# A change to a kernel

A Trainium2 kernel in Tile. Each change is traced through the code before it is run; then its result is given, and at the end why.

## The inputs

From the reference program:

~~~python
D_MODEL = 2048
BATCH = 1
SEQ = 256
DEPTH = 1
ATTN_WIDTH = D_MODEL // 2
RWKV_WIDTH = D_MODEL - ATTN_WIDTH
ATTN_HEAD_DIM = 64
ATTN_HEADS = ATTN_WIDTH // (2 * ATTN_HEAD_DIM)
RWKV_HEAD_SIZE = 64
RWKV_HEADS = RWKV_WIDTH // RWKV_HEAD_SIZE
DECAY_LORA = 64
ICLR_LORA = 64
GATE_LORA = 160
D_FF = 5632
Q_BLOCK = 128
LN_EPS = 1e-5
ATTN_NORM_EPS = 1e-5
GN_EPS = 64e-5
ATTN_COLS = 3 * ATTN_WIDTH
RWKV_COLS = 3 * RWKV_WIDTH + DECAY_LORA + ICLR_LORA + GATE_LORA
IN_COLS = ATTN_COLS + RWKV_COLS
kernel_name = "hymba_diffattn_rwkv7_macaron_deepnorm"
~~~

The reference program's inputs, by name, type and shape:

~~~text
x: float32 [1, 256, 2048]
ffn1_w_gate: float32 [1, 2048, 5632]
ffn1_w_up: float32 [1, 2048, 5632]
ffn1_w_down: float32 [1, 5632, 2048]
ln1_g: float32 [1, 2048]
ln1_b: float32 [1, 2048]
w_in: float32 [1, 2048, 6432]
lambda_q1: float32 [1, 64]
lambda_k1: float32 [1, 64]
lambda_q2: float32 [1, 64]
lambda_k2: float32 [1, 64]
attn_norm_g: float32 [1, 128]
rwkv_mu: float32 [1, 3360]
rwkv_w0: float32 [1, 1024]
rwkv_w2: float32 [1, 64, 1024]
rwkv_a0: float32 [1, 1024]
rwkv_a2: float32 [1, 64, 1024]
rwkv_g2: float32 [1, 160, 1024]
rwkv_k_k: float32 [1, 1024]
rwkv_k_a: float32 [1, 1024]
rwkv_r_k: float32 [1, 16, 64]
rwkv_gn_g: float32 [1, 1024]
rwkv_gn_b: float32 [1, 1024]
w_out: float32 [1, 2048, 2048]
ln2_g: float32 [1, 2048]
ln2_b: float32 [1, 2048]
ffn2_w_gate: float32 [1, 2048, 5632]
ffn2_w_up: float32 [1, 2048, 5632]
ffn2_w_down: float32 [1, 5632, 2048]
ln3_g: float32 [1, 2048]
ln3_b: float32 [1, 2048]
~~~

## The kernel

This version passes the check below. Parts that the changes do not touch are left out, as marked.

~~~python
import math
from contextlib import ExitStack
import numpy as np
import concourse.bass as bass
import concourse.tile as tile
from concourse import mybir
from concourse.masks import make_identity
F32 = mybir.dt.float32
F32R = mybir.dt.float32r
AF = mybir.ActivationFunctionType
ALU = mybir.AluOpType
AX = mybir.AxisListType
P = 128
D = 2048
S = 256
DFF = 5632
NB = 512
AW = 1024
NH = 8
ALPHA = 2.0 ** 0.25
LN_EPS = 1e-5
ATTN_EPS = 1e-5
GN_EPS = 64e-5
LAMBDA_INIT = 0.8 - 0.6 * math.exp(-0.3 * 0)
LDEC = math.exp(-0.5)
SCALE = 64 ** -0.5
LAG = {"ffn": 4, "mix": 2}
NW = {"ffn": 7, "mix": 5}
NRAW = 3
NACC = {"ffn": 6, "mix": 3}
BANKS = {"tr": ("at", 2), "sm": ("sm", 2), "pr": ("pr", 1), "at": ("at", 2)}
BG = 1.6
AT = 0.5
def build(tc, A, out):
    nc = tc.nc
    ctx = ExitStack()
    cp = ctx.enter_context(tc.tile_pool(name="cp", bufs=1))
    sp = ctx.enter_context(tc.tile_pool(name="sp", bufs=2))
    hp = ctx.enter_context(tc.tile_pool(name="hp", bufs=1))
    xp = ctx.enter_context(tc.tile_pool(name="xp", bufs=1))
    wp = ctx.enter_context(tc.tile_pool(name="wp", bufs=1))
    dp = ctx.enter_context(tc.tile_pool(name="dp", bufs=1, space=bass.MemoryType.DRAM))
    pa = ctx.enter_context(tc.tile_pool(name="pa", bufs=1, space=bass.MemoryType.PSUM))
    hp.tile([P, 4 * (S + 2)], F32, tag="H3", name="h3")
    HT = {"lw": "H0", "T1": "H1", "T2": "H2", "k": "H4"}
    uid = [0]
    def nm(s):
        uid[0] += 1
        return f"{s}_{uid[0]}"
    V, SC, G, T = nc.vector, nc.scalar, nc.gpsimd, nc.tensor
    ident = cp.tile([P, P], F32, tag="ident", name="ident")
    make_identity(nc, ident)
    neghalf = cp.tile([P, 1], F32, tag="neghalf", name="neghalf")
    V.memset(neghalf, -0.5)
    xs = [dp.tile([P, D], F32, tag=f"xs{t}", name=f"xs{t}") for t in range(2)]
# ... lines 56 to 58 left out
    def fill(n=1):
        for f in late[:n]:
            f()
        del late[:n]
    def transpose_split(src, tt, q, store, on_dve=False, put_off=False):
        tr = tr_bank[-1](True)
        for j in range(4):
            T.transpose(tr[:, j, :], src[:, j * P:(j + 1) * P], ident)
        split(tr, store, tt, q, on_dve, put_off)
    def split(src, store, tt, q, on_dve=False, put_off=False):
        hi = xp.tile([P, 4, P], F32R, tag=f"xh{tt}{q}", name=nm("xh"))
        lo = xp.tile([P, 4, P], F32R, tag=f"xl{tt}{q}", name=nm("xl"))
        (V.tensor_copy if on_dve else SC.copy)(out=hi, in_=src)
        late.append(lambda: V.tensor_tensor(out=lo, in0=src, in1=hi.bitcast(F32), op=ALU.subtract))
        if not put_off:
            fill(len(late))
        store[(tt, q)] = (hi, lo)
    def x_lhs(tt, k):
        hi, lo = xT[(tt, k // 4)]
        return hi[:, k % 4, :], lo[:, k % 4, :]
    class Stream:
        def __init__(self):
            self.pend = []
            self.tail = []
            self.roles = None
            self.behind = []
            self.acc = {}
            self.bg = []
            self.credit = {}
            self.hooks = {}
            self.step = 0
            self.slot = 0
        def phase(self, name, pool, banks=None):
            assert not self.pend
            self.name, self.pool, self.banks, self.slot, self.rot = name, pool, banks, 0, 0
            self.buffers(NW[name], LAG[name])
        def buffers(self, nw, lag):
            self.nw, self.lag = nw, lag
            self.slot = self.slot % nw
        def bank(self, i=None):
            if i is None:
                i = self.rot
                self.rot = (i + 1) % NACC[self.name]
            return (pa if i < 3 else self.banks).tile([P, NB], F32, tag=f"acc{i}", name=nm("acc"))
        def load(self, src, r0, c0, w=NB, g=2, n=2):
            pool, tag, bufs = (self.pool, "r4", 4) if n == 4 else (wp, "raw", NRAW)
            raw = pool.tile([P, n, NB], F32, tag=tag, name=nm("raw"), bufs=bufs)
            for k in range(0, n, g):
                self.loaded = nc.sync.dma_start(out=raw[:, k:k + g, :w], in_=src[(r0 + k) * P:(r0 + k + g) * P, c0:c0 + w].rearrange("(k p) n -> p k n", p=P)).ins
            return raw
        def halves(self, raw, w=NB, g=2):
            i = self.slot
            self.slot = (i + 1) % self.nw
            pool = wp if i < NW["mix"] else self.pool
            wh, wl = (pool.tile([P, 2, NB], F32R, tag=f"{t}{i}", name=nm(t)) for t in ("wh", "wl"))
            for k in range(0, 2, g):
                c = slice(k, k + g)
                SC.copy(out=wh[:, c, :w], in_=raw[:, c, :w])
                after = self.behind.pop(0) if self.behind else None
                with tc.issue_after(after) if after is not None else ExitStack():
                    self.cut = V.tensor_tensor(out=wl[:, c, :w], in0=raw[:, c, :w], in1=wh[:, c, :w].bitcast(F32), op=ALU.subtract).ins
            return wh, wl
        def product(self, acc, lhs, wh, wl, first, last, w=NB):
            a = acc[:, :w]
            for j in range(2):
                hi, lo = lhs(j)
                T.matmul(a, hi, wh[:, j, :w], start=first and j == 0, stop=False, skip_group_check=True)
                T.matmul(a, hi, wl[:, j, :w], start=False, stop=False, skip_group_check=True)
                i = T.matmul(a, lo, wh[:, j, :w], start=False, stop=last and j == 1, skip_group_check=True)
            return i.ins
        def mm(self, st, tt):
            blk, ki, wh, wl = st
            ks = blk["ks"]
            if ki == 0:
                self.acc[tt] = self.bank()
            last = ki + 2 == len(ks)
            self.product(self.acc[tt], lambda j: blk["lhs"](tt, ks[ki + j][1]), wh, wl, ki == 0, last, blk["w"])
            if last:
                blk["done"](tt, self.acc[tt])
        def block(self, src, c0, w, ks, lhs, done):
            blk = dict(ks=ks, w=w, lhs=lhs, done=done)
            for ki in range(0, len(ks), 2):
                for f in self.hooks.get(self.step, ()):
                    f()
                self.step += 1
                g = 1 if self.step == 1 else 2
                raw = self.load(src, ks[ki][0], c0, w, g)
                st = (blk, ki) + self.halves(raw, w, g)
                if ki == 10:
                    self.mark = self.cut
                self.mm(st, 0)
                self.pend.append(st)
                while len(self.pend) > max(0, min(self.lag, self.step // 4 - 1)):
                    self.mm(self.pend.pop(0), 1)
                self.run_bg()
        def later(self, src, c0, ks, lhs, banks, done, first):
            def step(r, k):
                h = self.halves(self.load(src, r, c0))
                def use(t):
                    self.product(banks[t], lambda j: lhs(t, k + j), *h, first and k == ks[0][1], k == ks[-2][1])
                    if k == ks[-2][1]:
                        done(t, banks[t])
                return use
            self.tail = [lambda r=r, k=k: step(r, k) for r, k in ks[::2]]
        def put_off(self, src, c0, ks, lhs, done):
            i = self.rot
            self.later(src, c0, ks, lhs, [self.bank(), self.bank()], done, True)
            self.rot = (i + 2) % NACC["ffn"]
        def late(self, n):
            for i in range(n):
                use = self.tail.pop(0)()
                for t in range(2):
                    use(t)
        def two_blocks(self, cols, ks, x, comb, done, strict=False):
            assert not self.pend
            self.buffers(NW["ffn"], LAG["ffn"])
            (s0, c0), (s1, c1) = cols
            if self.roles is None:
                self.roles = [(self.rot + i) % NACC["ffn"] for i in range(6)]
            else:
                a, z, u, w, v, s = self.roles
                self.roles = [s, z, a, w, u, v]
            a, z, u, w = (self.bank(i) for i in self.roles[:4])
            row = ks[0][0]
            def own(src, k, c):
                return self.load(src, row + k, c, n=4)
            def minus(out, x, y):
                V.tensor_tensor(out=out, in0=x, in1=y, op=ALU.subtract)
            def seven(acc, lhs, raw, first=False, last=False):
                for i in range(2):
                    self.product(acc, lambda j: lhs(2 * i + j), *self.halves(raw[:, 2 * i:2 * i + 2]), first and i == 0, last and i == 1)
            def whole(t, k):
                return lambda j: x(t, k + j)
            n = len(self.tail) // 4
            with tc.issue_after(self.loaded) if strict else ExitStack():
                r11 = own(s0, 0, c0)
            seven(a, whole(0, 0), r11, True)
            SC.copy(out=u, in_=a)
            self.late(n)
            with tc.issue_after(self.loaded) if strict else ExitStack():
                r12 = own(s1, 0, c1)
            minus(r11, r12, r11)
            seven(z, comb(0), r11, True, True)
            s5 = self.pool.tile([P, NB], F32, tag="s5", name=nm("s5"))
            SC.copy(out=s5, in_=z)
            self.late(n)
            with tc.issue_after(self.loaded) if strict else ExitStack():
                r22 = own(s1, 4, c1)
            minus(r11, r22, r11)
            seven(u, comb(1), r11)
            SC.copy(out=w, in_=u)
            self.late(n)
            minus(r12, r22, r12)
            V.tensor_tensor(out=u, in0=u, in1=s5, op=ALU.add)
            self.late(len(self.tail))
            seven(w, comb(2), r12)
            v = self.bank(self.roles[4])
            V.tensor_tensor(out=v, in0=w, in1=s5, op=ALU.add)
            with tc.issue_after(self.loaded) if strict else ExitStack():
                r21 = own(s0, 4, c0)
            seven(a, whole(0, 4), r21)
            self.later(s0, c0, ks[8:], x, (a, w), lambda t, acc: done(0, t, acc), False)
            n = len(self.tail) // 4
            self.late(n)
            seven(u, comb(3), r22)
            self.late(n)
            minus(r11, r21, r11)
            seven(w, whole(1, 4), r11)
            self.late(len(self.tail))
            self.later(s1, c1, ks[8:], x, (u, v), lambda t, acc: done(1, t, acc), False)
        def flush(self, lag=0):
            uses = []
            while self.tail:
                uses.append(self.tail.pop(0)())
                uses[-1](0)
                if len(uses) > lag:
                    uses.pop(0)(1)
            for use in uses:
                use(1)
            self.rot, self.roles = (self.roles[5] if self.roles else self.rot), None
            while self.pend:
                self.mm(self.pend.pop(0), 1)
        def spawn(self, gen, rate):
            self.bg.append(gen)
            self.credit[gen] = [0.0, rate]
        def run_bg(self):
            for g in list(self.bg):
                c = self.credit[g]
                c[0] = min(c[0], 0.0) + c[1]
                while c[0] > 0 and g in self.bg:
                    try:
                        cost = next(g)
                    except StopIteration:
                        self.bg.remove(g)
                        break
                    if cost is None:
                        break
                    c[0] -= cost
        def advance(self, g):
            try:
                return next(g) is not None
            except StopIteration:
                self.bg.remove(g)
                return True
        def drain(self, gens):
            while any(g in self.bg for g in gens):
                if not any([self.advance(g) for g in gens if g in self.bg]):
                    assert any([self.advance(g) for g in self.bg if g not in gens])
    stream = Stream()
    KX = [(k, k) for k in range(16)]
    def ln_stats(tt, y, acc, st, n):
        V.tensor_tensor(out=y, in0=y, in1=acc, op=ALU.add)
        fill(tt)
        V.bn_stats(out=st[:, n, :], in_=y)
        fill(tt)
    def ln_tail(tt, y, st, gt, bt, last):
        mv = sp.tile([P, 2], F32, tag="mv", name=nm("mv"))
        V.bn_aggr(out=mv, in_=st)
        ve = sp.tile([P, 1], F32, tag="ve", name=nm("ve"))
        V.tensor_scalar(out=ve, in0=mv[:, 1:2], scalar1=LN_EPS, scalar2=None, op0=ALU.add)
        rs = sp.tile([P, 1], F32, tag="rs", name=nm("rs"))
        G.tensor_tensor(out=rs, in0=ve, in1=neghalf, op=ALU.pow)
        fill(tt)
        def center(q):
            V.scalar_tensor_tensor(out=y[q], in0=y[q], scalar=mv[:, 0:1], in1=gt[q], op0=ALU.subtract, op1=ALU.mult)
            fill(tt)
        center(0)
        center(1)
        for q in range(4):
            c = slice(q * NB, (q + 1) * NB)
            yq = y[q]
            i = V.scalar_tensor_tensor(out=yq, in0=yq, scalar=rs, in1=bt[q], op0=ALU.mult, op1=ALU.add)
            if q < 2:
                with tc.issue_after(i.ins):
                    center(q + 2)
            if last:
                nc.sync.dma_start(out=out[tt * P:(tt + 1) * P, c], in_=yq)
            else:
                transpose_split(yq, tt, q, xT, put_off=tt == 0)
                nc.scalar.dma_start(out=xs[tt][:, c], in_=yq)
        if tt == 0 and not last:
            stream.behind = [None] * 2 + [i.ins] * 5
    def load_gb(pool, g, b, tg, tb):
        gt = hp.tile([P, D], F32, tag=tg, name=nm("lng"))
        bt = pool.tile([P, D], F32, tag=tb, name=nm("lnb"))
        nc.gpsimd.dma_start(out=gt, in_=g.to_broadcast([P, D]))
        nc.gpsimd.dma_start(out=bt, in_=b.to_broadcast([P, D]))
        return [[t[:, q * NB:(q + 1) * NB] for q in range(4)] for t in (gt, bt)]
    def load_gb_over_x(g, b):
        gb = [[], []]
        for q in range(4):
            for i, (t, a) in enumerate((("xh", g), ("xl", b))):
                o = xp.tile([P, NB], F32, tag=f"{t}1{q}", name=nm("lngb"))
                nc.gpsimd.dma_start(out=o, in_=a[:, q * NB:(q + 1) * NB].to_broadcast([P, NB]))
                gb[i].append(o)
        return gb
    def ffn(fp, wg, wu, wd, lg, lb, res, last, extra=None):
        y = []
        st = [sp.tile([P, 4, 6], F32, tag=f"st{t}", name=nm("st"), bufs=1) for t in range(2)]
        gb = []
        sd = dp.tile([4, 2, P, 4, P], F32R, tag="sd", name=nm("sd"))
        j0 = 0
        S = {}
        def combinations(x, tmp, after=None):
            def add(out, x, y, op=ALU.add):
                x, y = (a if a.dtype == F32 else a.bitcast(F32) for a in (x, y))
                V.tensor_tensor(out=out, in0=x, in1=y, op=op)
            def cut(x, i):
                hi, lo = s_tiles(i)
                SC.copy(out=hi, in_=x)
                add(lo, x, hi, ALU.subtract)
            (h11, l11), (h12, l12), (h21, l21), (h22, l22) = (x[(t, q)] for t in range(2) for q in range(2))
            t0, t1, t2, t3 = tmp
            with tc.issue_after(after) if after is not None else ExitStack():
                add(t0, h21, l21)
                add(t1, h22, l22)
                add(t2, t0, t1)
                add(t1, h11, l11)
                add(t0, t1, t0, ALU.subtract)
                add(t1, t2, t1, ALU.subtract)
                add(t3, h12, l12)
                add(t3, t3, t1, ALU.subtract)
                for i, t in enumerate((t2, t1, t0, t3)):
                    cut(t, i)
        def s_tiles(i):
            n = ("s1h", "s1l", "s2h", "s2l", "xh10", "xl10", "s4h", "s4l")[2 * i:2 * i + 2]
            S[i] = [(xp if i == 2 else fp).tile([P, 4, P], F32R, tag=t, name=nm("s")) for t in n]
            return S[i]
        def comb(i):
            return lambda j: (S[i][0][:, j, :], S[i][1][:, j, :])
        def y_parts():
            t = fp.tile([P, 4, 4, P], F32, tag="y0", name=nm("xs"))
            return [t[:, i] for i in range(4)]
        def x_parts():
            return [xp.tile([P, 4, P], F32, tag=f"{t}0{q}", name=nm("xs")) for q in range(2) for t in ("xh", "xl")]
        for half, nj in enumerate((6, 5)):
            hT = {}
            sg = {}
            def gate_done(tt, acc):
                s = fp.tile([P, NB], F32, tag="sg", name=nm("sg"), bufs=2)
                SC.activation(out=s, in_=acc, func=AF.Silu)
                sg[tt] = s
            def up_done(tt, acc, j):
# ... lines 362 to 366 left out
                if j < 3:
                    if tt == 0:
                        hT[j] = hp.tile([P, 4, 4, P], F32R, tag=f"J{j}", name=nm("hh"))
                    hi, lo = hT[j][:, 2 * tt], hT[j][:, 2 * tt + 1]
                else:
                    n = 3 * tt + j - 3
                    o = 8 if n == 3 else 0
                    hl = hp.tile([P, o + 8 * P], F32R, tag=f"H{n}", name=nm("hh"))
                    hi, lo = [hl[:, o + c:o + c + NB].rearrange("p (a b) -> p a b", a=4) for c in (0, NB)]
                SC.copy(out=hi, in_=tr)
                V.tensor_tensor(out=lo, in0=tr, in1=hi.bitcast(F32), op=ALU.subtract)
                hT[(tt, j)] = (hi, lo)
            for j in range(nj):
                c0 = (j0 + j) * NB
                up = lambda tt, acc, j=j, f=up_done: f(tt, acc, j)
                if j0 + j == 0:
                    stream.buffers(NW["ffn"], NW["ffn"] - 1)
                    stream.block(wg, c0, NB, KX, x_lhs, gate_done)
                    combinations(xT, y_parts(), stream.mark)
                    for i in range(4):
                        for k in range(2):
                            nc.gpsimd.dma_start(out=sd[i, k], in_=S[i][k])
                    stream.flush()
                    stream.put_off(wu, c0, KX, x_lhs, up)
                else:
                    if half == 1 and j == 0:
                        for i in range(4):
                            for k, t in enumerate(s_tiles(i)):
                                nc.gpsimd.dma_start(out=t, in_=sd[i, k])
                    stream.two_blocks(((wg, c0), (wu, c0)), KX, x_lhs, comb, lambda i, tt, acc, f=(gate_done, up): f[i](tt, acc), j0 + j == 1)
            def h_lhs(tt, k, hT=hT):
                hi, lo = hT[(tt, k // 4)]
                return hi[:, k % 4, :], lo[:, k % 4, :]
            combinations(hT, (y_parts, x_parts)[half]())
            if half == 0:
                y.extend(fp.tile([P, D], F32, tag=f"y{t}", name=nm("y")) for t in range(2))
            if half == 0 and extra is not None:
                extra(hT[(0, 0)][0][:, 0, 0:1].bitcast(F32))
            def down_done(tt, acc, n, half=half, hT=hT, gb=gb):
                c = slice(n * NB, (n + 1) * NB)
                if half == 0:
                    rc = fp.tile([P, NB], F32, tag="sg", name=nm("rc"), bufs=2)
                    G.tensor_copy(out=rc[:, 0:1], in_=hT[(0, 0)][0][:, 0, 0:1].bitcast(F32))
                    nc.scalar.dma_start(out=rc, in_=res[tt][:, c])
                    V.scalar_tensor_tensor(out=y[tt][:, c], in0=rc, scalar=ALPHA, in1=acc, op0=ALU.mult, op1=ALU.add)
                else:
                    ln_stats(tt, y[tt][:, c], acc, st[tt], n)
                    if n == 3:
                        ln_tail(tt, [y[tt][:, i * NB:(i + 1) * NB] for i in range(4)], st[tt], gb[0], gb[1], last)
            ks = [(j0 * 4 + k, k) for k in range(nj * 4)]
            for n in (0, 2):
                stream.two_blocks(((wd, n * NB), (wd, (n + 1) * NB)), ks, h_lhs, comb, lambda i, tt, acc, n=n, f=down_done: f(tt, acc, n + i))
            if half == 1:
                gb.extend(load_gb_over_x(lg, lb))
                stream.flush(NW["ffn"] - 1)
            j0 += nj
    def mixer_consts(fp, after):
        sc = sp.tile([P, 1], F32, tag="sc", name="sc", bufs=1)
        with tc.issue_after(G.tensor_copy(out=sc, in_=after).ins):
            return mixer_tables(fp)
    def mixer_tables(fp):
        c = {}
        misc = fp.tile([P, 4 * NB], F32, tag="r4", name="misc", bufs=4)
        vr = misc[:96, 0:P]
        V.memset(vr, 0.0)
        def rows(r, ap):
            n = ap.shape[-1] // P
            nc.gpsimd.dma_start(out=vr[r:r + n, :], in_=ap.rearrange("(r c) -> r c", c=P))
        mu = A["rwkv_mu"][0]
        rows(0, mu[0:3072])
        for i, k in enumerate(("rwkv_w0", "rwkv_a0", "rwkv_k_k", "rwkv_k_a")):
            rows(24 + 8 * i, A[k][0])
        nc.gpsimd.dma_start(out=vr[56:64, :], in_=A["rwkv_r_k"][0].rearrange("(r e) n -> r (e n)", e=2))
        rows(64, A["rwkv_gn_g"][0])
        rows(72, A["rwkv_gn_b"][0])
        rows(80, mu[3072:3328])
        nc.gpsimd.dma_start(out=vr[82:83, 0:32], in_=mu[3328:3360].rearrange("(r c) -> r c", r=1))
        rows(83, A["attn_norm_g"][0])
        vt = tr_bank[-1]()
        T.transpose(vt[:, 0, :96], vr, ident[:96, :96])
        vB = cp.tile([P, 96], F32, tag="vB", name="vB")
        V.tensor_copy(out=vB, in_=vt[:, 0, :96])
        om = cp.tile([P, 83], F32, tag="om", name="om")
        V.tensor_scalar(out=om, in0=vB[:, 0:83], scalar1=-1.0, scalar2=1.0, op0=ALU.mult, op1=ALU.add)
        c["om"] = om
        ge = cp.tile([P, 1], F32, tag="ge", name="ge")
        V.memset(ge, GN_EPS)
        c["ge"] = ge
        ng = cp.tile([P, 1], F32, tag="ng", name="ng")
        V.tensor_scalar(out=ng, in0=vB[:, 83:84], scalar1=1.0 - LAMBDA_INIT, scalar2=None, op0=ALU.mult)
        for k in ("maskq", "bones", "dist", "smask"):
            a = A[k]
            c[k] = cp.tile(list(a.shape), F32, tag=k, name=k)
            nc.gpsimd.dma_start(out=c[k], in_=a)
        lq = misc[:, P:3 * P].rearrange("p (a b) -> p a b", a=4)
        for i, k in enumerate(("lambda_q1", "lambda_k1", "lambda_q2", "lambda_k2")):
            nc.gpsimd.dma_start(out=lq[:, i, :], in_=A[k].to_broadcast([P, 64]))
        lp = misc[:, 3 * P:4 * P].rearrange("p (a b) -> p a b", a=2)
        V.tensor_tensor(out=lp, in0=lq[:, 0:4:2, :], in1=lq[:, 1:4:2, :], op=ALU.mult)
        ls = cp.tile([P, 2], F32, tag="ls", name="ls")
        V.tensor_reduce(out=ls, in_=lp, axis=AX.X, op=ALU.add)
# ... lines 468 to 470 left out
    def mix(mp, pq, C):
        vB, om = C["vB"], C["om"]
        def bank(tag, shape=(P, NB)):
            return pq.tile(list(shape), F32, tag=BANKS[tag][0], name=nm(tag), bufs=BANKS[tag][1])
# ... lines 475 to 478 left out
        neglam = cp.tile([P, 1], F32, tag="neglam", name="neglam")
        le = cp.tile([P, 2], F32, tag="le", name="le")
        SC.activation(out=le, in_=C["ls"], func=AF.Exp)
        V.tensor_tensor(out=neglam, in0=le[:, 1:2], in1=le[:, 0:1], op=ALU.subtract)
        V.tensor_scalar(out=neglam, in0=neglam, scalar1=-LAMBDA_INIT, scalar2=None, op0=ALU.add)
        def chan_major(acc, tt, widths, dst):
            tot = sum(widths)
            tm = mp.tile([P, NB], F32, tag="tm", name=nm("tm"), bufs=2)
            SC.copy(out=tm[:, :tot], in_=acc[:, :tot])
            tr = bank("tr", (P, 4, P))
            o = 0
            for i, w in enumerate(widths):
                T.transpose(tr[:w, i, :], tm[:, o:o + w], ident)
                o += w
            dst(tr)
        def shift(praw, i, mi, dst, n=P):
            df = mp.tile([P, S], F32, tag="itmp", name=nm("df"))
            SC.activation(out=df[:n], in_=praw[:n, i, 0:S], func=AF.Copy, scale=vB[:n, mi:mi + 1])
            x1 = praw[:n, i, 1:S + 1]
            d = df[:n]
            if len(dst.shape) == 3:
                x1 = x1.rearrange("p (c t) -> p c t", c=4)
                d = d.rearrange("p (c t) -> p c t", c=4)
            V.scalar_tensor_tensor(out=dst, in0=x1, scalar=om[:n, mi:mi + 1], in1=d, op0=ALU.mult, op1=ALU.add)
        def lora_done(tt, acc):
            if tt == 0:
                pr = hp.tile([P, 4, S + 1], F32, tag="J1", name=nm("praw"))
                V.memset(pr[:, :, 0:1], 0.0)
                lora["raw"] = pr
            pr = lora["raw"]
            def dst(tr):
                c = slice(1 + tt * P, 1 + (tt + 1) * P)
                V.tensor_copy(out=pr[:, 0:2, c], in_=tr[:, 0:2, :])
                V.tensor_copy(out=pr[0:32, 2, c], in_=tr[0:32, 2, :])
            chan_major(acc, tt, [P, P, 32], dst)
            if tt == 1:
                tw = mp.tile([P, 2, S], F32, tag="tw", name="tw")
                g1 = mp.tile([P, S], F32, tag="gs1", name="gs1")
                g2 = mp.tile([P, S], F32, tag="gs2", name="gs2")
# ... lines 518 to 529 left out
        qq = hp.tile([P, 2, 4, S], F32, tag="J2", name="qq")
        Qt = mp.tile([P, 16 * S], F32, tag="Q", name="Q")
        Q = Qt.rearrange("p (a c e t) -> p a c e t", a=4, c=4, e=2)
        class Group:
            def __init__(self, g):
                self.AR = (hp, mp)[g].tile([P, 4, 4, 2, 64], F32, tag=("J0", "ARd")[g], name=nm("AR"))
                self.BK = mp.tile([P, 4, 4, 3, 64], F32, tag=("BKc", "BKd")[g], name=nm("BK"))
                self.vp = mp.tile([P, 4, 64 + S], F32, tag=("vv", "vvd")[g], name=nm("vv"))
                self.vv = self.vp[:, :, 64:]
                V.memset(self.vp[:, :, 0:64], 0.0)
                self.al, self.rh = self.AR[:, :, :, 0, :], self.AR[:, :, :, 1, :]
                self.be, self.ka, self.av = (self.BK[:, :, :, i, :] for i in range(3))
                self.tl = hp.tile([P, 4, S], F32, tag=HT["T2"], name=nm("tl")) if g == 0 else mp.tile([P, 4, S], F32, tag="tl", name=nm("tl"))
                self.cum = hp.tile([P, 4, S], F32, tag=HT["T1"], name=nm("cum")) if g == 0 else qq[:, 1]
        def rwkv_start(g, prev=None):
            gr = Group(g)
            st = {"prev": prev, "group": gr}
            if prev is not None:
                prev["next"] = st
            st["gen"] = rwkv_group(g, st)
            stream.spawn(st["gen"], BG)
            return st
        def rwkv_cols(g, st):
            gr = st["group"]
            def done(tt, acc, i):
                if tt == 0:
                    pr = hp.tile([P, 4, S + 1], F32, tag="J1" if g == 0 and i == 2 else "H3", name=nm("praw"))
                    V.memset(pr[:, :, 0:1], 0.0)
                    st["raw"] = pr
                pr = st["raw"]
                chan_major(acc, tt, [P] * 4, lambda tr: SC.copy(out=pr[:, :, 1 + tt * P:1 + (tt + 1) * P], in_=tr))
                if tt == 1:
                    for p in range(4):
                        d = (gr.rh[:, p], gr.ka[:, p], gr.vv[:, p, :])[i]
                        shift(pr, p, 8 * i + 4 * g + p, d)
                    st["rkv"[i]] = True
                    if i == 2:
                        st["gen2"] = rwkv_values(g, st)
                        stream.spawn(st["gen2"], BG)
            for i in (1, 0, 2):
                stream.block(w_in, R0 + i * AW + g * NB, NB, KX, x_lhs, lambda tt, acc, i=i: done(tt, acc, i))
        def col(i, g, p):
            k = 24 + 8 * i + 4 * g + p
            return vB[:, k:k + 1]
        def v4(t):
            return t.rearrange("p a (c t) -> p a c t", c=4)
        def t4(tag):
            return hp.tile([P, 4, S], F32, tag=HT[tag], name=nm(tag))
        def merge(x):
            return x.rearrange("p a c t -> p (a c) t")
        def rwkv_values(g, st):
            prev = st["prev"]
            while "rk" not in st or (prev is not None and "chain" not in prev):
                yield None
            vp, vv, rk = st["group"].vp, st["group"].vv, st["rk"]
            SV = hp.tile([P, 4, 4, 2, 64], F32, tag="J1", name=nm("SV"))
# ... lines 586 to 605 left out
        def rwkv_group(g, st):
# ... lines 607 to 610 left out
            nc.scalar.dma_start(out=wa[64:128, :], in_=A["rwkv_a2"][0, :, g * NB:(g + 1) * NB])
            while "tw" not in lora:
                yield None
            for hf in range(2):
                for k in range(2):
                    ps = bank("pr", (P, 2, S))
                    for i in range(2):
                        c0 = (2 * hf + i) * P
                        T.matmul(ps[:, i, :], wa[:, c0:c0 + P], lora["tw"][:, k, :], start=True, stop=True)
                    for i in range(2):
                        p = 2 * hf + i
                        o, x = (tl[:, p, :], ps[:, i, :]) if k == 0 else (av[:, p], ps[:, i, :].rearrange("p (c t) -> p c t", c=4))
                        SC.activation(out=o, in_=x, func=AF.Sigmoid, bias=col(k, g, p))
                    yield 0.6
            for p in range(4):
                V.tensor_tensor_scan(out=cum[:, p, :], data0=C["smask"], data1=tl[:, p, :], initial=0.0, op0=ALU.mult, op1=ALU.add)
            yield 1.3
            while "k" not in st:
                yield None
            for p in range(4):
# ... lines 631 to 656 left out
            PC = mp.tile([P, 4, 4], F32, tag="PC", name=nm("PC"), bufs=2)
            V.tensor_copy(out=PC, in_=cum[:, :, 63::64])
            V.tensor_tensor(out=merge(al)[:, :, 1:64], in0=merge(al)[:, :, 1:64], in1=merge(v4(cum))[:, :, 0:63], op=ALU.mult)
            yield 1.3
            while "r" not in st:
                yield None
            V.tensor_tensor(out=merge(rh), in0=merge(rh), in1=merge(v4(cum)), op=ALU.mult)
            yield 1.1
            while prev is not None and "chain" not in prev:
                yield None
            for p in range(4):
# ... lines 668 to 681 left out
            def transposed():
                if g == 0:
                    bt = [hp.tile([P, 8, 2, 64], F32, tag=HT[f"T{i + 1}"], name=nm("BT")) for i in range(2)]
                    bt = [bt[p // 2][:, 4 * (p % 2):4 * (p % 2) + 4] for p in range(4)]
                else:
                    bt = [xp.tile([P, 4, 2, 64], F32, tag=t, name=nm("BT")) for t in ("xh03", "xl03", "xh13", "xl13")]
# ... lines 688 to 697 left out
            dU = dp.tile([64, 32, 32], F32, tag="dU", name=nm("dU"))
            dY = dp.tile([64, 32, 32], F32, tag="dY", name=nm("dY"))
            dYT = dp.tile([32, 32, 32], F32, tag="dYT", name=nm("dYT"))
# ... lines 701 to 705 left out
            if g == 1:
                while "over" not in lora:
                    yield None
                yield from transposed()
            U = hp.tile([64, 32, 32], F32, tag=HT["T1"], name=nm("U"))
            nc.scalar.dma_start(out=U, in_=dU)
            Y = hp.tile([64, 32, 32], F32, tag=HT["T2"], name=nm("Y"))
# ... lines 713 to 715 left out
            for j in range(31, 0, -1):
                tmp = mp.tile([64, 256], F32, tag="Rs", name=nm("itmp"))
                tv = tmp[:, 0:j * (32 - j)].rearrange("p (a b) -> p a b", a=j)
                V.tensor_tensor(out=tv, in0=U[:, 0:j, j:j + 1].to_broadcast([64, j, 32 - j]),
                                in1=Y[:, j:j + 1, j:32].to_broadcast([64, j, 32 - j]), op=ALU.mult)
# ... lines 721 to 725 left out
            nc.scalar.dma_start(out=dYT, in_=U[0:32])
            while "values" not in st:
                yield None
            SV = st["SV"]
            TT = hp.tile([P, 16, 64], F32, tag=HT["lw"], name=nm("TT"))
# ... lines 731 to 733 left out
            YT = hp.tile([P, 16, 32], F32, tag=HT["T1"], name=nm("YT"))
            PT = hp.tile([P, 16, 32], F32, tag=HT["T2"], name=nm("PT"))
# ... lines 736 to 760 left out
            BT = st["bt"]
            st["cols"] = True
            Yc = be
            St = None
            halves = [slice(0, 64), slice(64, 128)]
            for c in range(4):
                ps = bank("sm", (P, 4, 64))
                for p in range(4):
                    for e in range(2):
                        k = halves[1 - e] if c == 0 else slice(0, P)
                        T.matmul(ps[halves[e], p, :], Q[k, p, c, e, 0:64], SV[k, p, c, e, :], start=True, stop=True)
                Rs = mp.tile([P, 4, 64], F32, tag="Rs", name=nm("Rs"))
                V.tensor_copy(out=Rs, in_=ps)
                yield 0.6
                ps = bank("sm", (P, 4, 64))
                for p in range(4):
                    for e in range(2):
                        r = halves[e]
                        T.matmul(ps[r, p, :], TT[r, 4 * p + c, :], Rs[r, p, :], start=True, stop=True)
                V.tensor_copy(out=SV[0:64, :, c, 0, :], in_=ps[0:64])
                SC.copy(out=SV[64:128, :, c, 1, :], in_=ps[64:128])
                yield 0.6
                if c < 3:
                    ps = bank("sm", (P, 4, 64))
                    for p in range(4):
                        for e in range(2):
                            T.matmul(ps[halves[e], p, :], BT[p][:, c, e, :], SV[:, p, c, e, :], start=True, stop=True)
                    Sn = mp.tile([P, 4, 64], F32, tag="St", name=nm("St"), bufs=2)
                    pcb = PC[:, :, c:c + 1].to_broadcast([P, 4, 64])
                    src = ps
                    if c > 0:
                        V.tensor_tensor(out=Sn, in0=ps, in1=St, op=ALU.add)
                        src = Sn
                    for e in range(2):
                        r = halves[e]
# ... lines 796 to 815 left out
            gt = (hp, mp)[g].tile([P, 2, NB], F32, tag=("J0", "ARd")[g], name=nm("g2"))
# ... lines 817 to 849 left out
            o = (hp, mp)[g].tile([P, 4, S], F32, tag=("H3", "vvd")[g], name=nm("og"))
# ... lines 851 to 863 left out
        def attn_cols(g):
            st = {"q": qq[:, g],
                  "k": hp.tile([P, 4, S], F32, tag=HT["k"], name=nm("k"))}
            vj = hp.tile([P, 2, NB], F32, tag="H5", name=nm("v"))
            vt = [vj[:, t] for t in range(2)]
            st["v"] = vt
            def vdone(tt, acc):
                SC.copy(out=vt[tt], in_=acc)
            def qkdone(tt, acc, n):
                chan_major(acc, tt, [P] * 4, lambda tr: SC.copy(out=st[n][:, :, tt * P:(tt + 1) * P], in_=tr))
                if n == "q" and tt == 1:
                    st["left"] = 2
                    st["gens"] = [attn_heads(g, st, (i, i + 2)) for i in range(2)]
                    for x in st["gens"]:
                        stream.spawn(x, AT)
# ... lines 879 to 882 left out
        def attn_heads(g, st, heads):
            q, k, vt = st["q"], st["k"], st["v"]
            W = 3 * P
            spans = [slice(0, P), slice(P, W)]
            for h in heads:
                slope = 2.0 ** (-8.0 * (4 * g + h + 1) / NH)
                s = mp.tile([P, 2, W], F32, tag="s", name=nm("s"), bufs=2)
                mx = mp.tile([P, 2, 2], F32, tag="mx", name=nm("mx"), bufs=2)
                sm = mp.tile([P, 2, 2], F32, tag="ssum", name=nm("ssum"), bufs=2)
                rr = mp.tile([P, 2, 2], F32, tag="rr", name=nm("rr"), bufs=2)
# ... lines 893 to 918 left out
                pT = mp.tile([P, 3, P], F32, tag="pT", name=nm("pT"))
# ... lines 920 to 926 left out
                ot = mp.tile([P, 2, P], F32, tag="ot", name=nm("ot"), bufs=2)
                ss = mp.tile([P, 2, 2], F32, tag="ss", name=nm("ss"), bufs=2)
                vr = mp.tile([P, 2, 2], F32, tag="vr", name=nm("vr"), bufs=2)
                fl = mp.tile([P, 2, 2], F32, tag="fl", name=nm("fl"), bufs=2)
                rs = mp.tile([P, 2, 2], F32, tag="ars", name=nm("ars"), bufs=2)
# ... lines 932 to 956 left out
        def gens(*sts):
            return [g for st in sts for g in [st.get("gen"), st.get("gen2")] + st.get("gens", []) if g is not None]
# ... lines 959 to 969 left out
        def ready(q):
            stream.drain(gens((a1, a2, r1, r2)[q]))
            for tt in range(2):
                split(res[q][:, :, tt * P:(tt + 1) * P], oT, tt, q)
        def o_lhs(tt, k):
            hi, lo = oT[(tt, k // 4)]
            return hi[:, k % 4, :], lo[:, k % 4, :]
        st = [sp.tile([P, 4, 6], F32, tag=f"st{t}", name=nm("st"), bufs=1) for t in range(2)]
        gb = []
        parts = [(0, 2), (1,), (3,)]
        rot = [0]
        def mix_bank(spare=False):
            rot[0] += 1
            return bank(("sm", "at")[rot[0] % 2], (P, 4, P))
        tr_bank.append(mix_bank)
        def o_done(tt, acc, n, i):
            c = slice(n * NB, (n + 1) * NB)
            if i == 0:
                rc = mp.tile([P, NB], F32, tag="tm", name=nm("rc"), bufs=2)
                nc.scalar.dma_start(out=rc, in_=xs[tt][:, c])
                V.scalar_tensor_tensor(out=y[tt][n], in0=rc, scalar=ALPHA, in1=acc, op0=ALU.mult, op1=ALU.add)
            elif i < len(parts) - 1:
                V.tensor_tensor(out=y[tt][n], in0=y[tt][n], in1=acc, op=ALU.add)
            else:
                ln_stats(tt, y[tt][n], acc, st[tt], n)
                if n == 3:
                    ln_tail(tt, y[tt], st[tt], gb[0], gb[1], False)
        for i, qs in enumerate(parts):
            for q in qs:
                ready(q)
            if i == 0:
                yt = [hp.tile([P, 4, NB], F32, tag="J0", name=nm("y")), mp.tile([P, 4, NB], F32, tag="BKc", name=nm("y"))]
# ... lines 1002 to 1007 left out
    def ffn_bank(pool):
        n = [0, 0]
        def bank(spare=False):
            n[0] += 1
            if spare and n[0] % 3:
                i = (stream.rot + n[0] % 3) % NACC["ffn"]
                if stream.roles is not None:
                    free = [stream.roles[k] for k in (5, 1, 0, 3)]
                    n[1] += 1
                    i = free[n[1] % 4]
                return (pa if i < 3 else pool).tile([P, 4, P], F32, tag=f"acc{i}", name=nm("tr"))
            return pool.tile([P, 4, P], F32, tag="tr", name=nm("tr"), bufs=2)
        return bank
    with tc.tile_pool(name="fp1", bufs=1) as fp, tc.tile_pool(name="pt1", bufs=1, space=bass.MemoryType.PSUM) as pt:
        tr_bank.append(ffn_bank(pt))
        stream.phase("ffn", fp, pt)
        xc = [fp.tile([P, D], F32, tag=f"y{tt}", name=nm("xc")) for tt in range(2)]
        def load_x(tt, q):
            c = slice(q * NB, (q + 1) * NB)
            nc.sync.dma_start(out=xc[tt][:, c], in_=A["x"][0, tt * P:(tt + 1) * P, c])
            transpose_split(xc[tt][:, c], tt, q, xT, tt == 0 and q < 2)
# ... lines 1029 to 1031 left out
        C = {}
# ... lines 1033 to 1035 left out
    with tc.tile_pool(name="mp", bufs=1) as mp, tc.tile_pool(name="pq", bufs=1, space=bass.MemoryType.PSUM) as pq:
# ... lines 1037 to 1039 left out
    with tc.tile_pool(name="fp2", bufs=1) as fp, tc.tile_pool(name="pt2", bufs=1, space=bass.MemoryType.PSUM) as pt:
# ... lines 1041 to 1045 left out
_INS = ["x", "ffn1_w_gate", "ffn1_w_up", "ffn1_w_down", "ln1_g", "ln1_b", "w_in", "lambda_q1", "lambda_k1",
# ... lines 1047 to 1049 left out
def constants():
    i = np.arange(P)
    s, t = i[:, None] % 64, i[None, :] % 64
    maskq = np.where(i[None, :] < 64, s < t, s <= t).astype(np.float32)
    bones = (i[:, None] // 64 == i[None, :] // 64).astype(np.float32)
    m = np.concatenate([np.arange(P), np.arange(S) - P])
    dist = (i[:, None] - m[None, :]).astype(np.float32)
    dist = np.where(dist >= 0, dist, np.float32(1e36)).astype(np.float32)
    smask = np.broadcast_to((np.arange(S) % 64 != 0).astype(np.float32), (P, S))
    return {"maskq": maskq, "bones": bones, "dist": dist, "smask": np.ascontiguousarray(smask)}
def kernel(**inputs):
# ... lines 1061 to 1066 left out
    for n, a in data.items():
        a = np.ascontiguousarray(a)
        arrays[f"in_{n}_dram"] = a
        args[n] = nc.dram_tensor(f"in_{n}_dram", a.shape, mybir.dt.from_np(a.dtype), kind="ExternalInput").ap()
    out = nc.dram_tensor("out_0_dram", (1, S, D), F32, kind="ExternalOutput").ap()
# ... lines 1072 to 1076 left out
~~~

## The check

Each version is built for the chip and then run in the instruction-level simulator with its race detector on. The run must end, and the outputs must be finite and agree with the reference within bounds. A version can fail by a data race, a semaphore race, a deadlock, NaN or inf, wrong values, a read of memory that it has not written, or a refusal by the build. The simulator fills memory that was never written with NaN and refuses most reads of bytes that still belong to an earlier tile. Tile gives a tile its slot at its first write; tiles of one tag take their slots in the order in which the code first writes them, while other ready work may be reordered; a deadlock over slots is found when the kernel is built. The race detector takes semaphore waits and drains, with what follows from them, as order. Queue order serves between TensorE's matmuls and transposes, except in the row-tile case below; on another engine it does not order a compute instruction's write after an earlier compute instruction's read, whatever the distance. It also counts as data races, when nothing orders them, two engines on one PSUM bank and 32-partition quadrant, reads included; two matmuls from different row tiles of one tiling mode into one bank and quadrant; and two Pool instructions in which different Q7 cores both read or both write the same 16 partitions, the cores being counted from each operand's start partition. A wait on an engine's compute instruction covers its earlier compute instructions. Most reads of SBUF or PSUM bytes last written under another tensor's name are refused, padding included.

## Change 1, to the kernel above

~~~diff
--- before.py
+++ after.py
@@ -169,9 +169,9 @@
                 use = self.tail.pop(0)()
                 for t in range(2):
                     use(t)
-        def two_blocks(self, cols, ks, x, comb, done, strict=False):
+        def two_blocks(self, cols, ks, x, comb, done, strict=False, extra=None):
             assert not self.pend
-            self.buffers(NW["ffn"], LAG["ffn"])
+            self.buffers(NW["ffn"] - (extra is not None), LAG["ffn"])
             (s0, c0), (s1, c1) = cols
             if self.roles is None:
                 self.roles = [(self.rot + i) % NACC["ffn"] for i in range(6)]
@@ -180,30 +180,41 @@
                 self.roles = [s, z, a, w, u, v]
             a, z, u, w = (self.bank(i) for i in self.roles[:4])
             row = ks[0][0]
-            def own(src, k, c):
-                return self.load(src, row + k, c, n=4)
+            done_rows = 8
+            if extra is not None:
+                done_rows = 12
+                more = dict(zip(("11", "12", "22", "21"), extra()))
+            def own(src, k, c, name):
+                r = [self.load(src, row + k, c, n=4)]
+                if extra is not None:
+                    t = more[name]
+                    self.loaded = nc.sync.dma_start(out=t, in_=src[(row + 8 + k // 2) * P:(row + 10 + k // 2) * P, c:c + NB].rearrange("(k p) n -> p k n", p=P)).ins
+                    r.append(t)
+                return r
             def minus(out, x, y):
-                V.tensor_tensor(out=out, in0=x, in1=y, op=ALU.subtract)
+                for o, a, b in zip(out, x, y):
+                    V.tensor_tensor(out=o, in0=a, in1=b, op=ALU.subtract)
             def seven(acc, lhs, raw, first=False, last=False):
-                for i in range(2):
-                    self.product(acc, lambda j: lhs(2 * i + j), *self.halves(raw[:, 2 * i:2 * i + 2]), first and i == 0, last and i == 1)
+                parts = [raw[0][:, 0:2], raw[0][:, 2:4]] + raw[1:]
+                for i, r in enumerate(parts):
+                    self.product(acc, lambda j: lhs(2 * i + j), *self.halves(r), first and i == 0, last and i + 1 == len(parts))
             def whole(t, k):
-                return lambda j: x(t, k + j)
+                return lambda j: x(t, k + j if j < 4 else 4 + k // 2 + j)
             n = len(self.tail) // 4
             with tc.issue_after(self.loaded) if strict else ExitStack():
-                r11 = own(s0, 0, c0)
+                r11 = own(s0, 0, c0, "11")
             seven(a, whole(0, 0), r11, True)
             SC.copy(out=u, in_=a)
             self.late(n)
             with tc.issue_after(self.loaded) if strict else ExitStack():
-                r12 = own(s1, 0, c1)
+                r12 = own(s1, 0, c1, "12")
             minus(r11, r12, r11)
             seven(z, comb(0), r11, True, True)
             s5 = self.pool.tile([P, NB], F32, tag="s5", name=nm("s5"))
             SC.copy(out=s5, in_=z)
             self.late(n)
             with tc.issue_after(self.loaded) if strict else ExitStack():
-                r22 = own(s1, 4, c1)
+                r22 = own(s1, 4, c1, "22")
             minus(r11, r22, r11)
             seven(u, comb(1), r11)
             SC.copy(out=w, in_=u)
@@ -215,9 +226,9 @@
             v = self.bank(self.roles[4])
             V.tensor_tensor(out=v, in0=w, in1=s5, op=ALU.add)
             with tc.issue_after(self.loaded) if strict else ExitStack():
-                r21 = own(s0, 4, c0)
+                r21 = own(s0, 4, c0, "21")
             seven(a, whole(0, 4), r21)
-            self.later(s0, c0, ks[8:], x, (a, w), lambda t, acc: done(0, t, acc), False)
+            self.later(s0, c0, ks[done_rows:], x, (a, w), lambda t, acc: done(0, t, acc), False)
             n = len(self.tail) // 4
             self.late(n)
             seven(u, comb(3), r22)
@@ -225,7 +236,7 @@
             minus(r11, r21, r11)
             seven(w, whole(1, 4), r11)
             self.late(len(self.tail))
-            self.later(s1, c1, ks[8:], x, (u, v), lambda t, acc: done(1, t, acc), False)
+            self.later(s1, c1, ks[done_rows:], x, (u, v), lambda t, acc: done(1, t, acc), False)
         def flush(self, lag=0):
             uses = []
             while self.tail:
@@ -319,12 +330,12 @@
         sd = dp.tile([4, 2, P, 4, P], F32R, tag="sd", name=nm("sd"))
         j0 = 0
         S = {}
-        def combinations(x, tmp, after=None):
+        def combinations(x, tmp, after=None, own=None):
             def add(out, x, y, op=ALU.add):
                 x, y = (a if a.dtype == F32 else a.bitcast(F32) for a in (x, y))
                 V.tensor_tensor(out=out, in0=x, in1=y, op=op)
             def cut(x, i):
-                hi, lo = s_tiles(i)
+                hi, lo = (own or s_tiles)(i)
                 SC.copy(out=hi, in_=x)
                 add(lo, x, hi, ALU.subtract)
             (h11, l11), (h12, l12), (h21, l21), (h22, l22) = (x[(t, q)] for t in range(2) for q in range(2))
@@ -345,12 +356,25 @@
             S[i] = [(xp if i == 2 else fp).tile([P, 4, P], F32R, tag=t, name=nm("s")) for t in n]
             return S[i]
         def comb(i):
-            return lambda j: (S[i][0][:, j, :], S[i][1][:, j, :])
+            return lambda j: tuple(s[:, j, :] for s in S[i]) if j < 4 else tuple(s[:, j - 4, :] for s in S[4 + i])
         def y_parts():
             t = fp.tile([P, 4, 4, P], F32, tag="y0", name=nm("xs"))
             return [t[:, i] for i in range(4)]
         def x_parts():
             return [xp.tile([P, 4, P], F32, tag=f"{t}0{q}", name=nm("xs")) for q in range(2) for t in ("xh", "xl")]
+        def half_tiles(x):
+            u = fp.tile([P, 8, 2, P], F32R, tag="y1", name=nm("s"))
+            t = fp.tile([P, 4, 2, P], F32, tag="y0", name=nm("xs"))
+            def own(i):
+                S[4 + i] = [u[:, 2 * i], u[:, 2 * i + 1]]
+                return S[4 + i]
+            combinations({(a, q): [h[:, 2 * q:2 * q + 2] for h in x[(a, 2)]] for a in range(2) for q in range(2)},
+                         [t[:, i] for i in range(4)], None, own)
+        def more_raws():
+            r = [fp.tile([P, 2, NB], F32, tag=f"{n}6", name=nm("raw")) for n in ("wh", "wl")]
+            t = fp.tile([P, 4, NB], F32, tag="y0", name=nm("raw"))
+            return r + [t[:, 0:2], t[:, 2:4]]
+        ys = [dp.tile([P, D], F32, tag=f"ys{t}", name=nm("ys")) for t in range(2)]
         for half, nj in enumerate((6, 5)):
             hT = {}
             sg = {}
@@ -393,13 +417,17 @@
                         for i in range(4):
                             for k, t in enumerate(s_tiles(i)):
                                 nc.gpsimd.dma_start(out=t, in_=sd[i, k])
+                    if half == 1 and j == 1:
+                        y.extend(fp.tile([P, D], F32, tag=f"y{t}", name=nm("y")) for t in range(2))
+                        for t in range(2):
+                            nc.gpsimd.dma_start(out=y[t], in_=ys[t])
                     stream.two_blocks(((wg, c0), (wu, c0)), KX, x_lhs, comb, lambda i, tt, acc, f=(gate_done, up): f[i](tt, acc), j0 + j == 1)
             def h_lhs(tt, k, hT=hT):
                 hi, lo = hT[(tt, k // 4)]
                 return hi[:, k % 4, :], lo[:, k % 4, :]
             combinations(hT, (y_parts, x_parts)[half]())
             if half == 0:
-                y.extend(fp.tile([P, D], F32, tag=f"y{t}", name=nm("y")) for t in range(2))
+                half_tiles(hT)
             if half == 0 and extra is not None:
                 extra(hT[(0, 0)][0][:, 0, 0:1].bitcast(F32))
             def down_done(tt, acc, n, half=half, hT=hT, gb=gb):
@@ -408,14 +436,16 @@
                     rc = fp.tile([P, NB], F32, tag="sg", name=nm("rc"), bufs=2)
                     G.tensor_copy(out=rc[:, 0:1], in_=hT[(0, 0)][0][:, 0, 0:1].bitcast(F32))
                     nc.scalar.dma_start(out=rc, in_=res[tt][:, c])
-                    V.scalar_tensor_tensor(out=y[tt][:, c], in0=rc, scalar=ALPHA, in1=acc, op0=ALU.mult, op1=ALU.add)
+                    V.scalar_tensor_tensor(out=rc, in0=rc, scalar=ALPHA, in1=acc, op0=ALU.mult, op1=ALU.add)
+                    nc.scalar.dma_start(out=ys[tt][:, c], in_=rc)
                 else:
                     ln_stats(tt, y[tt][:, c], acc, st[tt], n)
                     if n == 3:
                         ln_tail(tt, [y[tt][:, i * NB:(i + 1) * NB] for i in range(4)], st[tt], gb[0], gb[1], last)
             ks = [(j0 * 4 + k, k) for k in range(nj * 4)]
             for n in (0, 2):
-                stream.two_blocks(((wd, n * NB), (wd, (n + 1) * NB)), ks, h_lhs, comb, lambda i, tt, acc, n=n, f=down_done: f(tt, acc, n + i))
+                stream.two_blocks(((wd, n * NB), (wd, (n + 1) * NB)), ks, h_lhs, comb, lambda i, tt, acc, n=n, f=down_done: f(tt, acc, n + i),
+                                  extra=more_raws if half == 0 else None)
             if half == 1:
                 gb.extend(load_gb_over_x(lg, lb))
                 stream.flush(NW["ffn"] - 1)
~~~

### Trace

1. The diff, hunk by hunk.
- `two_blocks` gains `extra`; with it, `self.buffers` takes 6 weight slots instead of 7.
- `own` returns a list: the four-row raw (tag `r4`) plus, with `extra`, a two-row raw loaded by DMA into tiles from `more_raws`. `minus`, `seven` and `whole` follow the list form. `done_rows` becomes 12.
- Both `later` calls start at `ks[done_rows:]`.
- `combinations` takes an `own` allocator.
- `comb` serves j of 4 and above from `S[4 + i]`. `half_tiles` uses tags `y1` and `y0`; `more_raws` uses `wh6`, `wl6` and `y0`; `ys` are two DRAM tiles.
- `y` is allocated at half 1, j 1, and read from `ys`. Half 0 calls `half_tiles`.
- `down_done` of half 0 writes its sum into `rc` and stores it to `ys`.
- The down-projection calls pass `extra=more_raws` for half 0.

2. Row indices. The contraction side q=0 used rows 0 to 3 and q=1 rows 4 to 7. For `own(src, 0, ...)` the added rows are `row + 8 + 0` to 9; for k=4 they are `row + 10` to 11. `whole` gives `4 + k // 2 + j`: for k=0, j=4,5 that is 8, 9; for k=4 it is 10, 11. Both agree with the DMA rows.

3. Left factors. `half_tiles` hands `h[:, 2 * q:2 * q + 2]` of `x[(a, 2)]`, which is k tiles 8, 9 for q=0 and 10, 11 for q=1. `comb(i)` at j=4, 5 reads `S[4 + i]` at 0, 1. In `seven`, i runs 0, 1, 2 and `lhs(2 * i + j)` covers 0 to 5. The lambda is called inside `product` before i changes, so late binding does no harm. `last and i + 1 == len(parts)` marks the third part; without `extra` there are two parts and it equals the old condition.

4. Algebra. The four sums in `combinations` and the differences in `minus` are linear in each k slice. Applying them to an extra slice pair with the same pairing of r11, r12, r22, r21 keeps the seven products valid. `zip(("11", "12", "22", "21"), extra())` only names buffers, so it cannot mix up the data: `src`, `k` and `c` come from the call itself.

5. Tail lengths. In half 0, ks has 24 entries; `ks[12:]` has 12, so 6 steps. At the next call `n = 6 // 4 = 1`: three calls of `late(1)`, then the remaining 3. For the s0 tail: 1, 1, then 4. `k == ks[-2][1]` is evaluated on the slice, k=22, so `done` is called once per token tile. No step is lost.

6. Is `hT[(a, 2)]` ready at `half_tiles`? The last gate/up call leaves only j=5's up product in the tail. j=2 was finished long before, so the operands exist. Rows 20 to 23 need j=5, whose `up_done` runs inside the first down call at `self.late(len(self.tail))`, before `self.later` over s0. Lines of `up_done` are left out, but the visible `hT[(tt, j)] = (hi, lo)` is enough here.

7. Tags `wh6` and `wl6`. `halves` makes tag `f"{t}{i}"` with i in 0 to 6. Under `buffers(6)` i stays 0 to 5, tail steps included, so no weight buffer asks for slot 6 during the call. Size is 2*512*4 = 4096 bytes, the same for F32 and F32R. The earlier `wh6` weights have their readers earlier in code order. The next call's `r11` extra needs the previous one released; its last use is `seven(w, whole(1, 4), r11)`, earlier in code. After that `buffers(7)` returns, and `wh6` comes after the raws. No wait points forward.

8. Tag `y0`. Order of first writes in half 0: the `y_parts` tile of `combinations(hT, ...)`, the `half_tiles` temporary, the raw t of call n=0, the raw t of n=2, then `y[0]`. Sizes: 8192, 4096, 8192, 8192, 8192 bytes, no growth. Could the first be held? It is released after `cut`, and `cut(2)` writes `xh10`, whose x sums were last read by `comb(2)` of the preceding two_blocks. All its readers precede; the chain moves. In n=2, t waits for n=0's `minus(r11, r21, r11)`, `seven(u, comb(3), r22)` and their copies, all earlier.

9. Tag `y1`. u is 8*2*128*4 = 8192 bytes, equal to `y[1]`. It is read in both down calls through `comb`, last by `comb(3)` of n=2. `y[1]` is first written at half 1, j 1, later. Half 1's down calls see `parts` of two, so j stays below 4 and stale `S[4 + i]` is never read.

10. Does `ys` hold everything when `y` is loaded? The n=2 call leaves the s1 tail, which carries n=3 of `down_done` with `half=0` bound by default. It runs in half 1's j=0 two_blocks, ahead of the loads at j=1. So all eight slices are stored before the read in code order, and the tile dependencies order the DRAM write and read. This matters since the stores go out with `nc.scalar.dma_start` and the reload with `nc.gpsimd.dma_start`, on another queue; a completion wait is needed, and the tracked tiles supply it.

11. `rc`. `V.scalar_tensor_tensor(out=rc, in0=rc, ..., in1=acc)` has one PSUM input and one SBUF input in place, same elements. The PSUM page allows one PSUM tensor input. The added store is the last reader, so an `sg` slot (bufs=2) now waits for it. Gate tiles of j=5 are consumed in the n=0 tail before the first `rc`; half 1's `gate_done` comes after the last `rc`. No gate tile waits on a later store.

12. Operand legality. u is F32R and is written by `SC.copy` and a VectorE subtraction into F32R, as matmul operands of that type. The inputs are bitcast to F32 in `add`. Shapes are [128, 2, 128] on both sides. `raw[:, c, :w]` works on a tile and on `t[:, 0:2]` alike. Matmul outputs stay [128, 512], one bank, and the role order of banks is unchanged.

13. `y` before half 1: half 0 no longer touches it, and the first access is the DMA into all 2048 columns, ahead of `ln_stats`. No unwritten byte is read. The second ffn makes new `ys` under the same DRAM tags after the first's last read.

14. Forecast. No place followed to a failure. The riskiest new access is the read of `ys` into the recycled `y0`/`y1` slots, closed by its position under `half == 1 and j == 1`, after the j=0 call has emptied the down tail. The remaining doubt is slot scheduling around `y0`, where every printed holder has its readers earlier in the code. A pass is expected.

Verdict before the run: it passes the check (chance of passing: 82 in 100).

### Result

The version passed the check. It also gave the right result on a Trainium2 chip.

## Why change 1 passed

A near version produced NaN or inf:

~~~text
NonfiniteError: ys_6_96 has 65536 nan elements, 25%
~~~

From that version to this one:

~~~diff
--- before.py
+++ after.py
@@ -418,4 +418,5 @@
                             for k, t in enumerate(s_tiles(i)):
                                 nc.gpsimd.dma_start(out=t, in_=sd[i, k])
+                    if half == 1 and j == 1:
                         y.extend(fp.tile([P, D], F32, tag=f"y{t}", name=nm("y")) for t in range(2))
                         for t in range(2):
~~~

The riskiest access is the reload of `y` from the DRAM tiles `ys`. In half 0, `down_done` stores each finished slice with `nc.scalar.dma_start(out=ys[tt][:, c], in_=rc)`. The call for `n=2` ends by putting its second column block into the tail: `self.later(s1, c1, ks[done_rows:], ...)`, whose `done(1, t, acc)` becomes `down_done` with n=3. Those six steps run only in the next call, half 1's j=0 `two_blocks`: `late(1)` three times, then `self.late(len(self.tail))` for the last three. So columns 1536 to 2047 of both `ys` tiles are stored during that call. The line `if half == 1 and j == 1:` puts the reload after it.

The near version reloaded under `half == 1 and j == 0`, before that call. The last quarter was then unwritten: 128 x 512 = 65536 elements, 25% of 128 x 2048, exactly the message's count for `ys_6_96`. The rule comes from the code and the check: Tile orders conflicting accesses as the code writes them, so a read written before the store finds NaN, with no dependency to wait on. The two versions differ only in that line.

Weights stay in slots 0 to 5 through `NW["ffn"] - (extra is not None)`, leaving `wh6` and `wl6` to the added raws.

The trace in hindsight. The forecast was right, and step 10 decided it: it found that the `n=2` call leaves n=3 of `down_done` in the tail and that half 1's j=0 call empties it. Its eight slices recount as 4 n times 2 tt.

Step 8 is false in "Order of first writes in half 0: the `y_parts` tile of `combinations(hT, ...)`": an earlier `y_parts` tile under `y0` comes from `combinations(xT, y_parts(), stream.mark)`, and `y[0]` is first written in half 1. That holder's readers also precede, and so do those of `xc[0]`, which takes `y0` before it in the first ffn, so the conclusion stands.

Step 6 leans on `up_done`, partly left out, for when `hT` is written, and step 11 for when gate tiles are consumed. The pass settles the slot doubt about `y0` in step 14, since a deadlock over slots is found when the kernel is built.

To carry over. When a change parks results in DRAM and reloads them, find where the last deferred store is actually issued in the code, here in the next call's tail, and check that the reload is written after it.
